# A change to a kernel

A Trainium2 kernel in Tile. Each change is traced through the code before it is run; then its result is given, and at the end why.

## The inputs

From the reference program:

~~~python
D_MODEL = 1024
BATCH = 1
SEQ = 2048
DEPTH = 1
GRID_W = 64
CTX_LEN = 256
D_LRU = 1024
LRU_HEADS = 16
LRU_HEAD_DIM = D_LRU // LRU_HEADS
CONV_WIDTH = 4
CONV_PAD = (2, 1)
LRU_C = 8.0
D_POOL = 512
POOL_WINDOWS = (2, 4, 8, 16)
POOL_GROUP = D_POOL // len(POOL_WINDOWS)
D_FF = 4 * D_MODEL
N_BRANCH = 2
D_IN = 2 * D_LRU + D_POOL + N_BRANCH * D_MODEL
IN_SPLITS = (D_LRU, 2 * D_LRU, 2 * D_LRU + D_POOL)
N_MOD = 6
EPS = 1e-6
kernel_name = "hybrid_rglru_pool_dit_block"
_drawn_inputs = setup_inputs
def setup_inputs(seed: int = 0) -> dict:
    key = jax.random.key(seed)
    ks = jax.random.split(key, 24)
    f32 = jnp.float32
    D, L_ = D_MODEL, DEPTH
    def nrm(k, shape, scale):
        return jax.random.normal(k, shape, f32) * scale
    u = jax.random.uniform(ks[15], (L_, 2, D_LRU), f32, minval=0.9, maxval=0.999)
    return {
        "x": nrm(ks[0], (BATCH, SEQ, D), 1.0),
        "c": nrm(ks[1], (BATCH, D), 1.0),
        "ctx": nrm(ks[2], (BATCH, CTX_LEN, D), 1.0),
        "c_ctx": nrm(ks[3], (D,), 1.0),
        "w_ada": nrm(ks[4], (L_, D, N_MOD * D), 0.5 * D ** -0.5),
        "b_ada": nrm(ks[5], (L_, N_MOD * D), 0.02),
        "norm1_g": 1.0 + nrm(ks[6], (L_, D), 0.05),
        "norm2_g": 1.0 + nrm(ks[7], (L_, D), 0.05),
        "w_in": nrm(ks[8], (L_, D, D_IN), D ** -0.5),
        "conv_w": nrm(ks[9], (L_, CONV_WIDTH, D_LRU), CONV_WIDTH ** -0.5),
        "conv_b": nrm(ks[10], (L_, D_LRU), 0.02),
        "lru_w_r": nrm(ks[11], (L_, 2, LRU_HEADS, LRU_HEAD_DIM, LRU_HEAD_DIM), LRU_HEAD_DIM ** -0.5),
        "lru_b_r": nrm(ks[12], (L_, 2, D_LRU), 0.02),
        "lru_w_i": nrm(ks[13], (L_, 2, LRU_HEADS, LRU_HEAD_DIM, LRU_HEAD_DIM), LRU_HEAD_DIM ** -0.5),
        "lru_b_i": nrm(ks[14], (L_, 2, D_LRU), 0.02),
        "lru_lambda": jnp.log(u) - jnp.log1p(-u),
        "w_lru_out": nrm(ks[16], (L_, D_LRU, D), D_LRU ** -0.5),
        "pool_w": nrm(ks[17], (L_, len(POOL_WINDOWS), POOL_GROUP, POOL_GROUP), POOL_GROUP ** -0.5),
        "pool_scale": 1.0 + nrm(ks[18], (L_, D_POOL), 0.1),
        "w_pool_out": nrm(ks[19], (L_, D_POOL, D), D_POOL ** -0.5),
        "w_o": nrm(ks[20], (L_, D, D), D ** -0.5),
        "mlp_w1": nrm(ks[21], (L_, D, D_FF), D ** -0.5),
        "mlp_w2": nrm(ks[22], (L_, D_FF, D), D_FF ** -0.5),
        "final_g": 1.0 + nrm(ks[23], (D,), 0.05),
    }
def setup_inputs(seed=0):
    import zlib
    import numpy as np
    out = dict(_drawn_inputs(seed))
    spreads = {}
    factors = {'ctx': 8.0,
     'c_ctx': 4.294,
     'norm1_g': 3.902,
     'conv_b': 5.538,
     'lru_b_r': 29.634,
     'lru_b_i': 24.97,
     'pool_scale': 3.932,
     'norm2_g': 8.0}
    for name, (base, spread) in spreads.items():
        noise = np.random.default_rng([zlib.crc32(name.encode()), seed]).standard_normal(out[name].shape)
        drawn = base * np.exp(spread * noise) if base else spread * noise
        out[name] = __import__('jax').numpy.asarray(drawn.astype(out[name].dtype))
    for name, factor in factors.items():
        out[name] = (out[name] * factor).astype(out[name].dtype)
    return out
~~~

## The kernel

This version passes the check below. Parts that the changes do not touch are left out, as marked.

~~~python
from contextlib import ExitStack
import concourse.bass as bass
import concourse.tile as tile
from concourse import mybir
from concourse._compat import with_exitstack
F32 = mybir.dt.float32
F16 = mybir.dt.float16
I32 = mybir.dt.int32
AF = mybir.ActivationFunctionType
OP = mybir.AluOpType
AX = mybir.AxisListType
PSUM = bass.MemoryType.PSUM
DRAM = bass.MemoryType.DRAM
ABSMAX = bass.bass_isa.ReduceOp.absmax
P = 128
D = 1024
KT = 8
NB = 4
BW = 512
T = 2048
TC = 256
CO = 2056
L = CO + TC
# ... lines 24 to 27 left out
VC = {}
# ... lines 29 to 34 left out
GW = (342, 342, 340)
GT = (0, 684, 1368)
GMAX = max(GW)
HB = 512
@with_exitstack
def block_kernel(ctx: ExitStack, tc: tile.TileContext, a):
    nc = tc.nc
    V, S, G, TE = nc.vector, nc.scalar, nc.gpsimd, nc.tensor
    def pool(name, bufs, **kw):
        return tc.tile_pool(name=name, bufs=bufs, **kw)
    ctx.enter_context(tc.manual_schedule(engines={mybir.EngineType.SP}))
    cp = ctx.enter_context(pool("const", 1))
    sm = ctx.enter_context(pool("small", 4))
# ... lines 48 to 53 stand in the diff
    def ptile():
        return psum.tile([P, BW], F32, name="mm")
    def mm3(ps, ws, xs):
        n = 3 * len(ws)
        c = 0
        for (wh, wl), (xh, xl) in zip(ws, xs):
# ... lines 60 to 62 left out
    def scale_of(m, k, up=14):
        with tc.high_priority(offset=PRIO):
            return scale_of_(m, k, up)
    def scale_of_(m, k, up):
        g = sm.tile([P, k], F32, name=f"sc_g{k}")
        G.partition_all_reduce(g, m, P, ABSMAX)
        e = sm.tile([P, k], I32, name=f"sc_e{k}")
        V.tensor_scalar(e, g.bitcast(I32), 0x7F800000, None, op0=OP.bitwise_and)
        inv = sm.tile([P, k], F32, name=f"sc_inv{k}", bufs=8 if k == 1 else 4)
# ... lines 72 to 75 left out
    def absmax(out, x):
        V.tensor_reduce(out, x, axis=AX.X, op=OP.max, apply_absolute_value=True)
    def split(hi, lo, x, s):
        S.activation(hi, x, AF.Copy, scale=s)
        V.scalar_tensor_tensor(lo, x, s, hi, op0=OP.mult, op1=OP.subtract)
    def mul_small(x, y, k, name):
        o = sm.tile([P, k], F32, name=name)
        V.tensor_scalar(o, x, y, None, op0=OP.mult)
        return o
    def prep(srcs, joint=False, w16=None):
        k = len(srcs)
        raws, m = [], sm.tile([P, k], F32, name=f"wm{k}")
        for i, src in enumerate(srcs):
# ... lines 89 to 93 left out
        if joint:
            mj = sm.tile([P, 1], F32, name="wmj")
            V.tensor_reduce(mj, m, axis=AX.X, op=OP.max)
            m = mj
        s, inv = scale_of(m, 1 if joint else k)
# ... lines 99 to 113 left out
    def vc(name):
        o, w = VC[name]
        return vec[:, o:o + w]
    def vcol(name, i):
        o, _ = VC[name]
        return vec[:, o + i:o + i + 1]
    sil = cp.tile([P, KT, 2], F32, name="sil")
    sg = cp.tile([P, 16], F32, name="sg")
# ... lines 122 to 131 left out
    V.tensor_scalar(sp_z, sp_e, 2.0, None, op0=OP.add)
    V.reciprocal(sp_z, sp_z)
    V.tensor_tensor(sp_z, sp_z, sp_e, op=OP.mult)
    sp_q = cp.tile([P, 16], F32, name="sp_q")
    V.tensor_tensor(sp_q, sp_z, sp_z, op=OP.mult)
    sp_h = cp.tile([P, 16], F32, name="sp_h")
    V.memset(sp_h, 2.0 / 21)
    for k in (19, 17, 15, 13, 11, 9, 7, 5, 3, 1):
        V.tensor_tensor(sp_h, sp_h, sp_q, op=OP.mult)
        V.tensor_scalar(sp_h, sp_h, 2.0 / k, None, op0=OP.add)
    V.tensor_tensor(sp_h, sp_h, sp_z, op=OP.mult)
    V.scalar_tensor_tensor(sp_h, nlam, 0.0, sp_h, op0=OP.max, op1=OP.add)
    nsp8 = cp.tile([P, 16], F32, name="nsp8")
    V.tensor_scalar(nsp8, sp_h, -8.0, None, op0=OP.mult)
    sp4 = cp.tile([P, 16], F32, name="sp4")
    V.tensor_scalar(sp4, sp_h, 4.0, None, op0=OP.mult)
    z_d = [dram.tile([P, T], F32, name=f"z{j}") for j in range(KT)]
    y_d = [dram.tile([P, T], F32, name=f"y{j}") for j in range(4)]
    s_d = [[dram.tile([P, T], F32, name=f"s{i}_{n}") for n in range(KT)] for i in range(2)]
# ... lines 151 to 162 stand in the diff
        out = []
        for h in range(2):
            t = slot([P, 4, w])
            nc.sync.dma_start(t, src[:, 4 * h:4 * h + 4, :])
            out.append(t)
        return out
    def rstd(total, w, rs):
        ps = psm.tile([P, BW], F32, name="sm")
        TE.matmul(ps[:, :w], ones, total, start=True, stop=True)
        S.activation(rs, ps[:, :w], AF.Sqrt, bias=eps, scale=1.0 / D)
        V.reciprocal(rs, rs)
        return rs
    def rstd_of(x, w, t_tile):
        acc = None
        for q in range(4):
# ... lines 178 to 181 left out
            else:
                acc = sq
# ... lines 184 to 201 left out
    def load_x(b):
        t = apool.tile([P, KT, BW], F32, name=f"A{b}")
        nc.sync.dma_start(t, a["xT"][b])
        xb.append(t)
    def norm_x(x, w, eng):
        t = slot([P, 4, BW])[:, :, :w]
        with tc.high_priority(offset=PRIO // 2):
# ... lines 209 to 213 left out
            rs = rstd(t[:, 0, :], w, t[:, 1, :])
# ... lines 215 to 222 left out
    fills = [(i, n) for i in range(2) for n in range(KT)]
    def fetch_fill(k):
        for f in fills[k:k + 1]:
            fetch(("f",) + f, a["w_gt"][8 * f[0] + f[1]])
# ... lines 227 to 244 left out
        with tc.high_priority(offset=PRIO):
# ... lines 246 to 251 left out
    def ada1_dve(wt, c):
        acc = slot([P, 512])
# ... lines 254 to 274 left out
    with tc.high_priority(offset=PRIO):
# ... lines 276 to 279 left out
    def affine(scale, shift, g, m, up=14):
        gm = cp.tile([P, KT], F32, name=f"gm{m}")
        V.scalar_tensor_tensor(gm, scale, 1.0, g, op0=OP.add, op1=OP.mult)
        bd = sm.tile([P, 2], F32, name="bd")
        absmax(bd[:, 0:1], gm)
        absmax(bd[:, 1:2], shift)
        V.scalar_tensor_tensor(bd[:, 0:1], bd[:, 0:1], 32.0, bd[:, 1:2], op0=OP.mult, op1=OP.add)
        s, inv = scale_of(bd[:, 0:1], 1, up)
        V.tensor_scalar(gm, gm, s, None, op0=OP.mult)
        sh = cp.tile([P, KT], F32, name=f"sh{m}")
        V.tensor_scalar(sh, shift, s, None, op0=OP.mult)
        iv = cp.tile([P, 1], F32, name=f"iv{m}")
        V.tensor_copy(iv, inv)
        return gm, sh, iv
    def aff1(c):
        return affine(mod1[:, 8:16, c], mod1[:, 0:8, c], vc("g1"), c)
    with tc.high_priority(offset=PRIO):
        aff = [aff1(0)]
    inv_h = aff[0][2]
    def make_h1(b):
        x, rs, sc = xs.pop(b)
# ... lines 301 to 304 left out
    def small_weights(src):
# ... lines 306 to 310 left out
        s, inv = scale_of(m, 1)
# ... lines 312 to 314 left out
    def ada_piece(q):
        acc = slot([P, D])
# ... lines 317 to 327 left out
        ps = psm.tile([P, BW], F32, name="sm")
# ... lines 329 to 333 left out
    class Fill:
        def __init__(self, tile_of=None):
            self.id = fills.pop(0)
            (self.w,), inv = wq.pop(("f",) + self.id)
            self.iv = mul_small(inv, inv_h, 1, "ivf")
            self.t = slot([P, T]) if tile_of is None else tile_of([P, T])
# ... lines 340 to 343 left out
        def evac(self, ps, b):
            S.activation(self.t[:, b * BW:b * BW + BW], ps, AF.Sigmoid, scale=self.iv)
        def store(self):
            nc.scalar.dma_start(s_d[self.id[0]][self.id[1]], self.t)
    def fill(tile_of=None):
# ... lines 349 to 354 stand in the diff
            self.j = j
            (self.w,), invw = wq.pop(("u", j))
            self.iv = sm.tile([P, 2], F32, name="ivu")
            V.tensor_tensor(self.iv[:, 0:1], invw, inv_h, op=OP.mult)
            self.invw = invw
            self.up = up = slot([P, UPL])
            G.memset(up[:, 0:2], 0.0)
            G.memset(up[:, 2 + T:2 + CO], 0.0)
            G.memset(up[:, 2 + L:UPL], 0.0)
# ... lines 364 to 378 left out
        def conv(self):
# ... lines 380 to 385 left out
            um = sm.tile([P, 1], F32, name="um")
            absmax(um, uc)
            su, invu = scale_of(um, 1)
            self.u16 = slot([P, 2, L], F16)
            split(self.u16[:, 0], self.u16[:, 1], uc, su)
            self.ivg = mul_small(invg, invu, 1, "ivg")
        def gates(self, between=()):
            j, uc, u16, g16 = self.j, self.uc, self.u16, self.g16
            self.RI = []
            rest = list(between)
            c = 0
            for d in range(2):
                R, I = slot([P, L]), slot([P, L])
                for o, w in BLK:
                    for i, dst in ((0, R), (1, I)):
                        ps = ptile()
                        wi = (2 * d + i) * 128
                        mm3(ps[:, :w], [(g16[:, 0, wi:wi + 128], g16[:, 1, wi:wi + 128])],
                            [(u16[:, 0, o:o + w], u16[:, 1, o:o + w])])
# ... lines 405 to 410 stand in the diff
                self.RI.append((R, I))
            for f in rest:
                f()
        def scans(self):
            j, RI = self.j, self.RI
            self.h = []
            for d in range(2):
                R, I = RI[d]
                Tt, A = slot([P, L]), slot([P, L])
                S.activation(Tt, R, AF.Tanh, scale=sp4[:, 8 * d + j:8 * d + j + 1])
                S.activation(A, R, AF.Exp, scale=nsp8[:, 8 * d + j:8 * d + j + 1])
                S.activation(R, Tt, AF.Sqrt)
                V.scalar_tensor_tensor(Tt, A, 1.0, Tt, op0=OP.add, op1=OP.mult)
                G.tensor_scalar(A, Tt, -1.0, 1.0, op0=OP.mult, op1=OP.add)
                V.scalar_tensor_tensor(R, A, 1.0, R, op0=OP.add, op1=OP.mult)
# ... lines 426 to 434 left out
        def gate(self):
            j = self.j
            (w,), invw = wq.pop(("g", j))
            iv = mul_small(invw, inv_h, 1, "ivp")
# ... lines 439 to 514 left out
    def spare(shape):
        return hcp.tile(shape, F32, name="hc")
    last = Fill(spare)
    fetch(("g", KT - 1), a["w_gl"][KT - 1])
    cur.gates([lambda b=b: last.block(b) for b in range(NB)])
# ... lines 520 to 524 left out
    def pool_sums(pi):
        (w,), invw = wq.pop(("p", pi))
        iv = mul_small(invw, inv_h, 1, "ivp")
# ... lines 528 to 536 left out
        lo, hi = 0, L
        for s in range(pi + 1):
            n = slot([P, L])
            if s == 0:
                lo, hi = 1, L
                V.tensor_tensor(n[:, lo:hi], c[:, lo - 1:hi - 1], c[:, lo:hi], op=OP.add)
            else:
                hs = 1 << (s - 1)
                lo, hi = lo + hs, hi - hs
# ... lines 546 to 549 left out
        V.tensor_tensor(m, m, rows(pt), op=OP.subtract)
        mf = m.rearrange("p r c -> p (r c)")
        mx = sm.tile([P, 1], F32, name="um")
        absmax(mx, mf)
        s, inv = scale_of(mx, 1)
        m16 = slot([P, 2, T], F16)
        split(m16[:, 0], m16[:, 1], mf, s)
        ivy = mul_small(inv, invpw, 1, "ivy")
        return m16, mul_small(ivy, vcol("ps", pi), 1, "ivy2")
    def pool_mix(pi, m16, iv):
        y = slot([P, T])
        wi = pi * 128
        for b in range(NB):
            ps = ptile()
            sl = slice(b * BW, b * BW + BW)
            mm3(ps, [(pw16[:, 0, wi:wi + 128], pw16[:, 1, wi:wi + 128])], [(m16[:, 0, sl], m16[:, 1, sl])])
            S.activation(y[:, sl], ps, AF.Copy, scale=iv)
        absmax(ymax[:, pi:pi + 1], y)
        nc.scalar.dma_start(y_d[pi], y)
    fetch(("p", 2), a["w_p"][2])
    cur.gate()
    pend = {3: pool_sums(3)}
# ... lines 572 to 579 stand in the diff
    pool_mix(2, *pend[2])
    fill(spare)
    fetch_fill(0)
    pend[0] = pool_sums(0)
# ... lines 584 to 684 stand in the diff
            self.ev, self.done, self.ps = ev, done, {}
        def product(self, n):
            ao, bo, bank = PROD[n]
            if bank not in self.ps:
                self.ps[bank] = ptile()[:, :self.w]
                first = True
            else:
                first = False
            ps = self.ps[bank]
            for k in range(self.m):
                ah, al = self.aop(ao, k)
                bh, bl = self.bop(bo, k)
                for i, (l, r) in enumerate(((ah, bh), (ah, bl), (al, bh))):
                    TE.matmul(ps, l, r, start=(first and k == 0 and i == 0),
                              stop=(k == self.m - 1 and i == 2),
                              skip_group_check=(bank != "Y"))
            self.ev(n, ps)
    pend = [None]
    def run(job):
        prev = pend[0]
        for who, n in ((job, 1), (prev, 3), (prev, 7), (job, 5), (job, 2), (prev, 4), (job, 6)):
            if who is not None:
                who.product(n)
# ... lines 708 to 764 stand in the diff
        o = sm.tile([P, 1], F32, name=name, bufs=6)
        V.tensor_tensor(o, x, y, op=OP.mult)
        return o
    def values(out, iv, then):
        e = {}
        def ev(n, ps):
            if n in (1, 5, 6):
                e[n] = e_tile(ps.shape[-1])
                S.activation(e[n], ps, AF.Copy, scale=iv)
            elif n == 4:
                o = out(1, 0) if out else e_tile(ps.shape[-1])
                S.activation(o, ps, AF.Copy, scale=iv)
                then(1, 0, o)
            else:
                of, (r, c) = {2: (1, (0, 0)), 7: (5, (1, 1)), 3: (6, (0, 1))}[n]
                o = out(r, c) if out else e[of]
                V.scalar_tensor_tensor(o, ps, iv, e[of], op0=OP.mult, op1=OP.add)
                then(r, c, o)
        return ev
    def sums(acc, cs):
        def ev(n, ps):
            for r, c in {1: [(0, 0)], 2: [(0, 0)], 3: [(0, 1)], 4: [(1, 0)], 5: [(1, 1)], 6: [(0, 1)], 7: [(1, 1)]}[n]:
                o = acc(r, c)
                V.scalar_tensor_tensor(o, ps, cs(r), o, op0=OP.mult, op1=OP.add)
        return ev
    def inv_of(kind, i):
        b = BASE[kind] + i
        return inv_u[:, b:b + 1]
    class Stage:
        def __init__(self, g):
# ... lines 795 to 839 stand in the diff
            w = self.w
            m = sm.tile([P, 1], F32, name="um")
            V.tensor_reduce(m, self.mx[:, :, 0], axis=AX.X, op=OP.max)
            s, inv = scale_of(m, 1, UP)
            self.inv_m = sm.tile([P, 1], F32, name="ivm")
            V.tensor_copy(self.inv_m, inv)
            self.mc = []
            fs = []
            for k in range(4):
                k0, k1 = self.mt[k], self.mt[k + 4]
                if k % 2 == 0:
                    f = f_tile(w)
                t = f[:, 3 * (k % 2):3 * (k % 2) + 3, :]
                b12 = k0[:, 1, :]
                sub(V, t[:, 1, :], k1[:, 1, :], b12)
# ... lines 855 to 890 stand in the diff
            return
        for c in range(2):
            e = e_tile(w)
            S.activation(e, x[:, c, :], AF.Square)
            G.tensor_tensor(acc[:, c, :], acc[:, c, :], e, op=OP.add)
    def root(acc, w):
        for c in range(2):
            ps = psm.tile([P, BW], F32, name="sm")[:, :w]
# ... lines 899 to 919 stand in the diff
        w = GW[g]
        rs = xm_tile(w)
        nc.sync.dma_start(rs, rs_d[g])
        h2[g] = []
        for k in range(4):
            f = f_tile(w)
            for n, sl in ((k, slice(0, 4, 3)), (k + 4, slice(1, 3))):
                x = f[:, sl, :]
                nc.sync.dma_start(x, x1_d[g][:, n, :].rearrange("p (c t) -> p c t", c=2))
                V.scalar_tensor_tensor(x, x, aff2[0][:, n:n + 1], rs, op0=OP.mult, op1=OP.mult)
                S.activation(x, x, AF.Identity, bias=aff2[1][:, n:n + 1])
            t_sums(V, f[:, 0, :], f[:, 1, :], f[:, 2, :], f[:, 3, :], f)
            c = c_tile()
            for lo, hi in ((0, 4), (4, 7)):
# ... lines 934 to 939 stand in the diff
            t = xm_tile(GW[g])
            nc.sync.dma_start(t, x1_d[g][:, n, :].rearrange("p (c t) -> p c t", c=2))
            x1[g].append(t)
# ... lines 943 to 949 stand in the diff
            if "f" not in box:
                box["f"] = f_tile(w)
                fs.append(box["f"])
            return box["f"][:, {(0, 0): 0, (1, 0): 1, (1, 1): 2, (0, 1): 3}[r, c], :]
        def done():
            f = box["f"]
            S.activation(f[:, 0:4, :], f[:, 0:4, :], AF.Relu)
            S.activation(f[:, 0:4, :], f[:, 0:4, :], AF.Square, accum_out=ss[:, q % 2:q % 2 + 1])
# ... lines 958 to 964 stand in the diff
        def then():
            m = sm.tile([P, 1], F32, name="um")
            V.tensor_reduce(m, ss, axis=AX.X, op=OP.max)
            s, inv = scale_of(m, 1, UP)
# ... lines 969 to 992 stand in the diff
        box = {}
        def after(nq):
            if nq == 0:
                box["acc"] = xm_tile(w)
            for r in range(2):
                square_sum(box["acc"], x1[g][nq + 4 * r], w, nq == 0 and r == 0)
            if nq == 3:
                root(box["acc"], w)
                for n in range(KT):
                    x = x1[g][n]
# ... lines 1003 to 1012 stand in the diff
                load_x1(g)
# ... lines 1014 to 1020 stand in the diff
def _tiles(w, cols):
    k, n = w.shape[0] // P, cols[1] - cols[0]
    return w[:, cols[0]:cols[1]].reshape(k, P, n).transpose(1, 0, 2).reshape(P, k * n)
def layout(i):
    import numpy as np
# ... lines 1026 to 1032 left out
    o["vec"] = cat([col(g["c"][0]), col(g["c_ctx"]), col(g["b_ada"][0]), col(g["norm1_g"][0]), col(g["norm2_g"][0]),
                    col(g["final_g"]), col(g["conv_w"][0]), col(g["conv_b"][0]), col(g["lru_b_r"][0]),
                    col(g["lru_b_i"][0]), col(g["lru_lambda"][0]), col(g["pool_scale"][0])], axis=1)
# ... lines 1036 to 1043 left out
    cols = lambda w, o, n: np.stack([tl(w, o + 128 * i) for i in range(n)])
# ... lines 1045 to 1073 left out
~~~

## The check

Each version is built for the chip and then run in the instruction-level simulator with its race detector on. The run must end, and the outputs must be finite and agree with the reference within bounds. A version can fail by a data race, a semaphore race, a deadlock, NaN or inf, wrong values, a read of memory that it has not written, or a refusal by the build. The simulator fills memory that was never written with NaN and refuses most reads of bytes that still belong to an earlier tile. Tile gives a tile its slot at its first write; tiles of one tag take their slots in the order in which the code first writes them, while other ready work may be reordered; a deadlock over slots is found when the kernel is built. The race detector takes semaphore waits and drains, with what follows from them, as order. Queue order serves between TensorE's matmuls and transposes, except in the row-tile case below; on another engine it does not order a compute instruction's write after an earlier compute instruction's read, whatever the distance. It also counts as data races, when nothing orders them, two engines on one PSUM bank and 32-partition quadrant, reads included; two matmuls from different row tiles of one tiling mode into one bank and quadrant; and two Pool instructions in which different Q7 cores both read or both write the same 16 partitions, the cores being counted from each operand's start partition. A wait on an engine's compute instruction covers its earlier compute instructions. Most reads of SBUF or PSUM bytes last written under another tensor's name are refused, padding included.

## Change 1, to the kernel above

~~~diff
--- before.py
+++ after.py
@@ -48,6 +48,8 @@
     p1 = ExitStack()
     apool = p1.enter_context(pool("apool", 1))
     ring = p1.enter_context(pool("ring", 4))
+    hcp = p1.enter_context(pool("hcp", 1, reuse_waits="tile"))
+    prep1 = p1.enter_context(pool("prep1", 1, reuse_waits="tile"))
     psum = ctx.enter_context(pool("psum", 7, space=PSUM))
     psm = ctx.enter_context(pool("psmall", 1, space=PSUM))
     dram = ctx.enter_context(pool("dram", 1, space=DRAM))
@@ -151,12 +153,91 @@
     zmax = cp.tile([P, KT], F32, name="zmax")
     ymax = cp.tile([P, 4], F32, name="ymax")
     mod2 = cp.tile([P, 4, KT], F32, name="mod2")
+    UP = 12
+    inv_u = cp.tile([P, 44], F32, name="inv_u")
+    BASE = {"po": 0, "lo": 4, "wo": 8, "w1": 12, "w2": 28}
+    stash = {}
+    def sub(e, o, x, y):
+        e.tensor_tensor(o, x, y, op=OP.subtract)
+    def unit_sources(kind, i):
+        if kind == "w2":
+            p, h = i // 2, i % 2
+            out = []
+            for k in range(2):
+                for c in range(2):
+                    src = a["w2"][2 * (2 * p + k) + c].rearrange("p (r n) -> p r n", r=2)[:, :, h * 256:h * 256 + 256]
+                    cols = slice(k * 256, k * 256 + 256)
+                    if c == 0:
+                        out.append((slice(0, 4, 3), cols, src))
+                    else:
+                        out.append((slice(1, 3), cols, src))
+            return out
+        name, n0, n1 = {"po": ("w_po", i, i + 4), "lo": ("w_lo", i, i + 4), "wo": ("w_o", i, i + 4),
+                        "w1": ("w1", 2 * i, 2 * i + 1)}[kind]
+        wd = 256 if kind == "po" else HB
+        c = slice(0, wd)
+        src0 = a[name][n0].rearrange("p (s c) -> p s c", s=2)
+        src1 = a[name][n1].rearrange("p (s c) -> p s c", s=2)
+        return [(slice(0, 2), c, src0), (slice(3, 1, -1), c, src1)]
+    prep_order = [(k, i) for k in ("po", "lo", "wo") for i in range(4)]
+    for q in range(9):
+        if q < 8:
+            prep_order += [("w1", 2 * q), ("w1", 2 * q + 1)]
+        if q:
+            prep_order += [("w2", 2 * q - 2), ("w2", 2 * q - 1)]
+    prep_pool = [prep1, 1]
+    busy = [False]
+    def prepare():
+        for kind, i in prep_order:
+            wd = 256 if kind == "po" else HB
+            pp, nb = prep_pool
+            busy[0] = True
+            r = pp.tile([P, 4, HB], F32, name="praw")[:, :, :wd]
+            for sl, c, src in unit_sources(kind, i):
+                if sl.step == -1:
+                    for n, k in ((3, 0), (2, 1)):
+                        nc.sync.dma_start(r[:, n, c], src[:, k, :])
+                else:
+                    nc.sync.dma_start(r[:, sl, c], src)
+            yield
+            m = sm.tile([P, 2], F32, name="wm2")
+            junk = pp.tile([P, 2, 7, 128], F16, name="pout", bufs=nb)
+            for h in range(2):
+                S.activation(junk.rearrange("p h o c -> p (h o c)")[:, :2 * wd], r[:, 2 * h:2 * h + 2, :],
+                             AF.Abs, accum_out=m[:, h:h + 1])
+            mj = sm.tile([P, 1], F32, name="wmj")
+            V.tensor_reduce(mj, m, axis=AX.X, op=OP.max)
+            s, inv = scale_of(mj, 1, UP)
+            su = sm.tile([P, 1], F32, name="su")
+            V.tensor_copy(su, s)
+            V.tensor_copy(inv_u[:, BASE[kind] + i:BASE[kind] + i + 1], inv)
+            t = dram.tile([P, 2, 7, wd], F16, name=f"st_{kind}{i}")
+            yield
+            for c0 in range(0, wd, 128):
+                c = slice(c0, c0 + 128)
+                f = pp.tile([P, 3, 128], F32, name="psum", bufs=nb)
+                u = pp.tile([P, 2, 7, 128], F16, name="pout", bufs=nb)
+                sub(G, f[:, 1, :], r[:, 0, c], r[:, 3, c])
+                G.tensor_tensor(r[:, 3, c], r[:, 3, c], r[:, 2, c], op=OP.add)
+                sub(G, f[:, 0, :], r[:, 3, c], r[:, 0, c])
+                sub(G, f[:, 2, :], r[:, 1, c], f[:, 0, :])
+                for x, lo, hi in ((r[:, :, c], 0, 4), (f, 4, 7)):
+                    S.activation(u[:, 0, lo:hi, :], x, AF.Copy, scale=su)
+                    V.scalar_tensor_tensor(u[:, 1, lo:hi, :], x, su, u[:, 0, lo:hi, :], op0=OP.mult, op1=OP.subtract)
+                nc.scalar.dma_start(t[:, :, :, c], u)
+                if c0 + 128 == wd:
+                    stash[(kind, i)] = t
+                    busy[0] = False
+                yield
+    prep_steps = prepare()
+    def tick(n=1):
+        for _ in range(n):
+            next(prep_steps, None)
     st = ExitStack()
-    i1 = st.enter_context(pool("icnt", 1))
+    i1 = st.enter_context(pool("icnt", 1, side="right"))
     icnt = i1.tile([P, 5, 64], F32, name="icnt")
     nc.sync.dma_start(icnt, a["icnt"])
-    slots = st.enter_context(pool("slots", 10, reuse_waits="tile"))
-    hcp = st.enter_context(pool("hcp", 1, reuse_waits="tile"))
+    slots = st.enter_context(pool("slots", 10, reuse_waits="tile", side="right"))
     def slot(shape, dt=F32):
         return slots.tile(shape, dt, name="slot")
     def load_x(src, w, sizes=4):
@@ -349,6 +430,7 @@
         f = Fill(tile_of)
         for b in range(NB):
             f.block(b)
+            tick()
         f.store()
     class Lru:
         def __init__(self, j):
@@ -405,6 +487,7 @@
                         S.activation(dst[:, o:o + w], ps[:, :w], AF.Sigmoid,
                                      bias=vcol("br" if i == 0 else "bi", 8 * d + j), scale=self.ivg)
                     c += 1
+                    tick()
                     if c % 2 == 0 and rest:
                         rest.pop(0)()
                 G.tensor_tensor(I, I, uc, op=OP.mult)
@@ -572,8 +655,6 @@
     fetch_fill(0)
     fetch(("p", 1), a["w_p"][1])
     pend[2] = pool_sums(2)
-    fill(spare)
-    fetch_fill(0)
     fetch(("p", 0), a["w_p"][0])
     pool_mix(3, *pend[3])
     pend[1] = pool_sums(1)
@@ -584,101 +665,88 @@
     pool_mix(1, *pend[1])
     fill(spare)
     fetch_fill(0)
+    fetch_fill(1)
     pool_mix(0, *pend[0])
-    while fills:
-        fill(spare)
     st.close()
+    st = ExitStack()
+    cpl = st.enter_context(pool("C", 8, reuse_waits="tile", side="right"))
+    fpl = st.enter_context(pool("F", 2, reuse_waits="tile", side="right"))
+    def c_tile():
+        return cpl.tile([P, 2, 7, GMAX], F16, name="C")
+    def f_tile(w):
+        return fpl.tile([P, 7, GMAX], F32, name="F")[:, :, :w]
+    def t_sums(e, b11, b21, b22, b12, f):
+        sub(e, f[:, 5, :], b22, b12)
+        sub(e, f[:, 3, :], b12, b11)
+        sub(e, f[:, 4, :], b22, f[:, 3, :])
+        sub(e, f[:, 6, :], b21, f[:, 4, :])
+    def split_f(f, s, w, cuts=((0, 4), (4, 7))):
+        c = c_tile()
+        for lo, hi in cuts:
+            S.activation(c[:, 0, lo:hi, :w], f[:, lo:hi, :], AF.Copy, scale=s)
+            V.scalar_tensor_tensor(c[:, 1, lo:hi, :w], f[:, lo:hi, :], s, c[:, 0, lo:hi, :w],
+                                   op0=OP.mult, op1=OP.subtract)
+        return c
+    def joint_scale(maxes, n):
+        m = sm.tile([P, 1], F32, name="um")
+        absmax(m, maxes)
+        s, inv = scale_of(m, 1, UP)
+        ks = cp.tile([P, 2], F32, name=f"ivk{n}")
+        V.tensor_copy(ks[:, 0:1], s)
+        V.tensor_copy(ks[:, 1:2], inv)
+        return ks[:, 0:1], ks[:, 1:2]
+    def from_dram(srcs, half, g, s, k):
+        w, t0 = GW[g], GT[g]
+        f = f_tile(w)
+        for src, sl in ((srcs[k], slice(0, 4, 3)), (srcs[k + half], slice(1, 3))):
+            nc.sync.dma_start(f[:, sl, :], src[:, t0:t0 + 2 * w].rearrange("p (c t) -> p c t", c=2))
+        t_sums(G, f[:, 0, :], f[:, 1, :], f[:, 2, :], f[:, 3, :], f)
+        return split_f(f, s, w)
+    aff2 = affine(mod2[:, 2, :], mod2[:, 1, :], vc("g2"), 2, UP)
+    inv_h2 = aff2[2]
+    s_z, inv_z = joint_scale(zmax, KT)
+    s_y, inv_y = joint_scale(ymax, 4)
+    y_0 = [from_dram(y_d, 2, 0, s_y, k) for k in range(2)]
+    z_0 = [from_dram(z_d, 4, 0, s_z, k) for k in range(4)]
+    fill(spare)
+    fill(spare)
+    while busy[0]:
+        tick()
     p1.close()
-    st = ExitStack()
-    xmp = st.enter_context(pool("xm", 12, reuse_waits="tile"))
+    print("units prepared before the second half", len(stash))
+    xmp = st.enter_context(pool("xm", 15, reuse_waits="tile"))
     wup = st.enter_context(pool("wu", 4, reuse_waits="tile"))
-    rawp = st.enter_context(pool("raw7", 2, reuse_waits="tile"))
-    cpl = st.enter_context(pool("C", 8, reuse_waits="tile"))
-    fpl = st.enter_context(pool("F", 2, reuse_waits="tile"))
     epl = st.enter_context(pool("E", 5, reuse_waits="tile"))
-    UP = 12
-    def sub(e, o, x, y):
-        e.tensor_tensor(o, x, y, op=OP.subtract)
+    prep_pool[:] = [st.enter_context(pool("prep2", 1, reuse_waits="tile")), 2]
     def xm_tile(w):
         return xmp.tile([P, 2, GMAX], F32, name="xm")[:, :, :w]
     def e_tile(w):
         return epl.tile([P, GMAX], F32, name="E")[:, :w]
-    inv_u = cp.tile([P, 40], F32, name="inv_u")
-    stash = {}
     units = {}
-    def unit_sources(kind, i):
-        if kind == "po":
-            return [(slice(0, 2), a["w_po"][i]), (slice(2, 4), a["w_po"][i + 4])]
-        if kind == "lo":
-            return [(slice(0, 2), a["w_lo"][i]), (slice(2, 4), a["w_lo"][i + 4])]
-        if kind == "wo":
-            return [(slice(0, 2), a["w_o"][i]), (slice(2, 4), a["w_o"][i + 4])]
-        if kind == "w1":
-            return [(slice(0, 2), a["w1"][2 * i]), (slice(2, 4), a["w1"][2 * i + 1])]
-        return [(slice(0, 4, 2), a["w2"][2 * i]), (slice(1, 4, 2), a["w2"][2 * i + 1])]
-    BASE = {"po": 0, "lo": 4, "wo": 8, "w1": 12, "w2": 28}
-    def prep_units(keys, keep):
-        wd = 256 if keys[0][0] == "po" else HB
-        m = sm.tile([P, 2], F32, name="wm2")[:, :len(keys)]
-        rs, us = [], []
-        for k, (kind, i) in enumerate(keys):
-            r = rawp.tile([P, 7, HB], F32, name="raw7")[:, :, :wd]
-            for sl, src in unit_sources(kind, i):
-                nc.sync.dma_start(r[:, sl, :], src.rearrange("p (s c) -> p s c", s=2))
-            rs.append(r)
-            u = wup.tile([P, 2, 7, HB], F16, name="wu")
-            units[(kind, i)] = u
-            us.append(u[:, :, :, :wd])
-        for k, (r, u) in enumerate(zip(rs, us)):
-            S.activation(u[:, 0, 0:4, :], r[:, 0:4, :], AF.Abs, accum_out=m[:, k:k + 1])
-            sub(G, r[:, 5, :], r[:, 0, :], r[:, 2, :])
-            G.tensor_tensor(r[:, 2, :], r[:, 2, :], r[:, 3, :], op=OP.add)
-            sub(G, r[:, 4, :], r[:, 2, :], r[:, 0, :])
-            sub(G, r[:, 6, :], r[:, 1, :], r[:, 4, :])
-        if len(keys) > 1:
-            mj = sm.tile([P, 1], F32, name="wmj")
-            V.tensor_reduce(mj, m, axis=AX.X, op=OP.max)
-            m = mj
-        s, inv = scale_of(m, 1, UP)
-        for (kind, i), r, u in zip(keys, rs, us):
-            b = BASE[kind] + (i // 2 if kind == "w2" else i)
-            if kind != "w2" or i % 2 == 0:
-                V.tensor_copy(inv_u[:, b:b + 1], inv)
-            for sl in (slice(0, 4), slice(4, 7)):
-                S.activation(u[:, 0, sl, :], r[:, sl, :], AF.Copy, scale=s)
-                V.scalar_tensor_tensor(u[:, 1, sl, :], r[:, sl, :], s, u[:, 0, sl, :], op0=OP.mult, op1=OP.subtract)
-            if keep:
-                t = dram.tile([P, 2, 7, wd], F16, name=f"st_{kind}{i}")
-                nc.scalar.dma_start(t, u)
-                stash[(kind, i)] = t
-    def load_units(keys):
-        for kind, i in keys:
+    order = []
+    for k, g in (("po", 0), ("lo", 0), ("po", 1), ("wo", 0), ("lo", 1), ("po", 2), ("wo", 1), ("lo", 2), ("w1", 0), ("wo", 2)):
+        order += [(g, (k, i)) for i in range(2 if k == "w1" else 4)]
+    for n in range(25):
+        g, q = n // 8, n % 8
+        if 0 < n < 24:
+            order += [(g, ("w1", 2 * q)), (g, ("w1", 2 * q + 1))]
+        if n:
+            g, q = (n - 1) // 8, (n - 1) % 8
+            order += [(g, ("w2", 2 * q)), (g, ("w2", 2 * q + 1))]
+    place = {k: n for n, k in enumerate(order)}
+    ahead = [0]
+    def ensure(g, key):
+        upto = min(place[(g, key)] + 2, len(order) - 1)
+        while ahead[0] <= upto:
+            kind, i = k = order[ahead[0]][1]
+            while k not in stash:
+                tick()
             wd = 256 if kind == "po" else HB
             u = wup.tile([P, 2, 7, HB], F16, name="wu")
-            nc.sync.dma_start(u[:, :, :, :wd], stash[(kind, i)])
-            units[(kind, i)] = u
-    order = []
-    for g in range(3):
-        order += [(g, [(k, i)]) for k in ("po", "lo", "wo") for i in range(4)]
-    for n in range(25):
-        g, q = n // 8, n % 8
-        if n < 24:
-            order += [(g, [("w1", 2 * q)]), (g, [("w1", 2 * q + 1)])]
-        if n:
-            g, q = (n - 1) // 8, (n - 1) % 8
-            order.append((g, [("w2", 2 * q), ("w2", 2 * q + 1)]))
-    place = {(g, k): n for n, (g, ks) in enumerate(order) for k in ks}
-    ahead = [0]
-    def ensure(g, key, more):
-        upto = min(place[(g, key)] + more, len(order) - 1)
-        while ahead[0] <= upto:
-            g_, ks = order[ahead[0]]
-            if g_ == 0:
-                prep_units(ks, True)
-            else:
-                load_units(ks)
+            nc.sync.dma_start(u[:, :, :, :wd], stash[k])
+            units[k] = u
             ahead[0] += 1
-    PROD = {1: (0, 0, "X"), 2: (1, 1, "Y"), 3: (6, 2, "Z"), 4: (3, 6, "X"), 5: (2, 3, "Z"), 6: (4, 4, "X"), 7: (5, 5, "X")}
+    PROD = {1: (0, 0, "X"), 2: (1, 1, "Y"), 3: (6, 2, "Z"), 4: (2, 6, "X"), 5: (3, 3, "Z"), 6: (4, 4, "X"), 7: (5, 5, "X")}
     class Job:
         def __init__(self, aop, bop, m, w, ev, done=None):
             self.aop, self.bop, self.m, self.w = aop, bop, m, w
@@ -708,57 +776,16 @@
                 if n == 4 and who.done:
                     who.done()
         pend[0] = job
-    def weights(keys, lo, wd):
-        us = [units[k] for k in keys]
+    def weights(key, first=0, step=128):
+        u = units[key]
         def aop(o, k):
-            if len(us) > 1:
-                u, c = us[k], lo
-            else:
-                u, c = us[0], lo + k * 128
+            c = first + k * step
             return u[:, 0, o, c:c + 128], u[:, 1, o, c:c + 128]
         return aop
     def acts(cs, w):
         def bop(o, k):
             return cs[k][:, 0, o, :w], cs[k][:, 1, o, :w]
         return bop
-    def c_tile():
-        return cpl.tile([P, 2, 7, GMAX], F16, name="C")
-    def f_tile(w):
-        return fpl.tile([P, 7, GMAX], F32, name="F")[:, :, :w]
-    def t_sums(e, b11, b21, b22, b12, f):
-        sub(e, f[:, 5, :], b22, b12)
-        sub(e, f[:, 3, :], b12, b11)
-        sub(e, f[:, 4, :], b22, f[:, 3, :])
-        sub(e, f[:, 6, :], b21, f[:, 4, :])
-    def split_f(f, s, w, cuts=((0, 4), (4, 7))):
-        c = c_tile()
-        for lo, hi in cuts:
-            S.activation(c[:, 0, lo:hi, :w], f[:, lo:hi, :], AF.Copy, scale=s)
-            V.scalar_tensor_tensor(c[:, 1, lo:hi, :w], f[:, lo:hi, :], s, c[:, 0, lo:hi, :w],
-                                   op0=OP.mult, op1=OP.subtract)
-        return c
-    def joint_scale(maxes, n):
-        m = sm.tile([P, 1], F32, name="um")
-        absmax(m, maxes)
-        s, inv = scale_of(m, 1, UP)
-        ks = cp.tile([P, 2], F32, name=f"ivk{n}")
-        V.tensor_copy(ks[:, 0:1], s)
-        V.tensor_copy(ks[:, 1:2], inv)
-        return ks[:, 0:1], ks[:, 1:2]
-    def from_dram(srcs, half, g, s):
-        w, t0 = GW[g], GT[g]
-        out = []
-        for k in range(half):
-            f = f_tile(w)
-            for src, sl in ((srcs[k], slice(0, 4, 3)), (srcs[k + half], slice(1, 3))):
-                nc.sync.dma_start(f[:, sl, :], src[:, t0:t0 + 2 * w].rearrange("p (c t) -> p c t", c=2))
-            t_sums(G, f[:, 0, :], f[:, 1, :], f[:, 2, :], f[:, 3, :], f)
-            out.append(split_f(f, s, w))
-        return out
-    aff2 = affine(mod2[:, 2, :], mod2[:, 1, :], vc("g2"), 2, UP)
-    inv_h2 = aff2[2]
-    s_y, inv_y = joint_scale(ymax, 4)
-    s_z, inv_z = joint_scale(zmax, KT)
     x1_d = [dram.tile([P, KT, 2 * GW[g]], F32, name=f"x1_{g}") for g in range(3)]
     rs_d = [dram.tile([P, 2, GW[g]], F32, name=f"rs_{g}") for g in range(3)]
     def small(x, y, name):
@@ -795,45 +822,43 @@
             self.g, self.w = g, GW[g]
             self.mt, self.x1 = {}, {}
             self.mx = sm.tile([P, KT, 2], F32, name="mx", bufs=2)
-        def load_y(self):
-            self.y = from_dram(y_d, 2, self.g, s_y)
-        def load_z(self):
-            self.z = from_dram(z_d, 4, self.g, s_z)
+            self.y, self.z = [], []
+        def load_y(self, k):
+            self.y.append(from_dram(y_d, 2, self.g, s_y, k))
+        def load_z(self, k):
+            self.z.append(from_dram(z_d, 4, self.g, s_z, k))
         def gates(self, which, n, t):
             t0 = GT[self.g]
             nc.sync.dma_start(t, s_d[which][n][:, t0:t0 + 2 * self.w].rearrange("p (c t) -> p c t", c=2))
-        def po(self):
-            for i in range(4):
-                ensure(self.g, ("po", i), 2)
-                for n in (i, i + 4):
-                    self.mt[n] = xm_tile(self.w)
-                    self.gates(1, n, self.mt[n])
-                def then(r, c, t, i=i):
-                    m = self.mt[i + 4 * r][:, c, :]
-                    G.tensor_tensor(m, m, t, op=OP.mult)
-                iv = small(inv_of("po", i), inv_y, "ivj")
-                run(Job(weights([("po", i)], 0, 256), acts(self.y, self.w), 2, self.w, values(None, iv, then)))
-        def lo(self):
-            for i in range(4):
-                ensure(self.g, ("lo", i), 2)
-                s = {}
+        def po(self, i):
+            ensure(self.g, ("po", i))
+            for n in (i, i + 4):
+                self.mt[n] = xm_tile(self.w)
+                self.gates(1, n, self.mt[n])
+            def then(r, c, t):
+                m = self.mt[i + 4 * r][:, c, :]
+                G.tensor_tensor(m, m, t, op=OP.mult)
+            iv = small(inv_of("po", i), inv_y, "ivj")
+            run(Job(weights(("po", i)), acts(self.y, self.w), 2, self.w, values(None, iv, then)))
+        def lo(self, i):
+            ensure(self.g, ("lo", i))
+            s = {}
+            for r in range(2):
+                s[r] = xm_tile(self.w)
+                self.gates(0, i + 4 * r, s[r])
+            def then(r, c, t):
+                m = self.mt[i + 4 * r][:, c, :]
+                G.tensor_tensor(t, t, s[r][:, c, :], op=OP.mult)
+                G.tensor_tensor(m, m, t, op=OP.add)
+            def done():
                 for r in range(2):
-                    s[r] = xm_tile(self.w)
-                    self.gates(0, i + 4 * r, s[r])
-                def then(r, c, t, s=s, i=i):
-                    m = self.mt[i + 4 * r][:, c, :]
-                    G.tensor_tensor(t, t, s[r][:, c, :], op=OP.mult)
-                    G.tensor_tensor(m, m, t, op=OP.add)
-                def done(i=i, s=s):
-                    for r in range(2):
-                        n = i + 4 * r
-                        junk = s[r]
-                        S.activation(junk, self.mt[n], AF.Abs, accum_out=self.mx[:, n, 0:1])
-                iv = small(inv_of("lo", i), inv_z, "ivj")
-                run(Job(weights([("lo", i)], 0, HB), acts(self.z, self.w), 4, self.w, values(None, iv, then), done=done))
-        def load_x(self):
+                    n = i + 4 * r
+                    S.activation(s[r], self.mt[n], AF.Abs, accum_out=self.mx[:, n, 0:1])
+            iv = small(inv_of("lo", i), inv_z, "ivj")
+            run(Job(weights(("lo", i)), acts(self.z, self.w), 4, self.w, values(None, iv, then), done=done))
+        def load_x(self, i):
             w, t0 = self.w, GT[self.g]
-            for n in (0, 4, 1, 5, 2, 6, 3, 7):
+            for n in (i, i + 4):
                 self.x1[n] = xm_tile(w)
                 nc.sync.dma_start(self.x1[n], a["xR"][:, n, t0:t0 + 2 * w].rearrange("p (c t) -> p c t", c=2))
         def merged(self):
@@ -855,36 +880,34 @@
                 sub(V, b12, b12, k0[:, 0, :])
                 sub(V, t[:, 0, :], k1[:, 1, :], b12)
                 sub(V, t[:, 2, :], k1[:, 0, :], t[:, 0, :])
-                fs.append(t)
-                self.mc.append(c_tile())
-            for part in range(4):
-                for k in range(4):
-                    c = self.mc[k]
-                    x, lo, hi = ((self.mt[k][:, 0:1, :], 0, 1), (self.mt[k][:, 1:2, :], 3, 4),
-                                 (self.mt[k + 4], 1, 3), (fs[k], 4, 7))[part]
-                    S.activation(c[:, 0, lo:hi, :w], x, AF.Copy, scale=s)
-                    V.scalar_tensor_tensor(c[:, 1, lo:hi, :w], x, s, c[:, 0, lo:hi, :w], op0=OP.mult, op1=OP.subtract)
-        def wo(self):
-            cs = sm.tile([P, 4, KT], F32, name="cso")
-            for i in range(4):
-                ensure(self.g, ("wo", i), 2)
-                iv = small(inv_of("wo", i), self.inv_m, "ivj")
-                V.tensor_scalar(cs[:, i, :], mod2[:, 0, :], iv, None, op0=OP.mult)
-                def acc(r, c, i=i):
-                    return self.x1[i + 4 * r][:, c, :]
-                def sc(r, i=i):
-                    return cs[:, i, i + 4 * r:i + 4 * r + 1]
-                def done(i=i):
-                    if i == 0:
-                        self.acc = xm_tile(self.w)
-                    for r in range(2):
-                        n = i + 4 * r
-                        nc.scalar.dma_start(x1_d[self.g][:, n, :], self.x1[n])
-                        square_sum(self.acc, self.x1[n], self.w, i == 0 and r == 0)
-                    if i == 3:
-                        root(self.acc, self.w)
-                        nc.scalar.dma_start(rs_d[self.g], self.acc)
-                run(Job(weights([("wo", i)], 0, HB), acts(self.mc, self.w), 4, self.w, sums(acc, sc), done=done))
+                c = c_tile()
+                self.mc.append(c)
+                for x, lo, hi in ((k0, 0, None), (k1, 1, 3), (t, 4, 7)):
+                    o = slice(0, 4, 3) if hi is None else slice(lo, hi)
+                    S.activation(c[:, 0, o, :w], x, AF.Copy, scale=s)
+                    V.scalar_tensor_tensor(c[:, 1, o, :w], x, s, c[:, 0, o, :w], op0=OP.mult, op1=OP.subtract)
+                yield
+        def wo(self, i):
+            if i == 0:
+                self.cs = sm.tile([P, 4, KT], F32, name="cso", bufs=2)
+            ensure(self.g, ("wo", i))
+            iv = small(inv_of("wo", i), self.inv_m, "ivj")
+            V.tensor_scalar(self.cs[:, i, :], mod2[:, 0, :], iv, None, op0=OP.mult)
+            def acc(r, c):
+                return self.x1[i + 4 * r][:, c, :]
+            def sc(r):
+                return self.cs[:, i, i + 4 * r:i + 4 * r + 1]
+            def done():
+                if i == 0:
+                    self.acc = xm_tile(self.w)
+                for r in range(2):
+                    n = i + 4 * r
+                    nc.scalar.dma_start(x1_d[self.g][:, n, :], self.x1[n])
+                    square_sum(self.acc, self.x1[n], self.w, i == 0 and r == 0)
+                if i == 3:
+                    root(self.acc, self.w)
+                    nc.scalar.dma_start(rs_d[self.g], self.acc)
+            run(Job(weights(("wo", i)), acts(self.mc, self.w), 4, self.w, sums(acc, sc), done=done))
     def square_sum(acc, x, w, first):
         if first:
             S.activation(acc, x, AF.Square)
@@ -899,21 +922,6 @@
             TE.matmul(ps, ones, acc[:, c, :], start=True, stop=True)
             S.activation(acc[:, c, :], ps, AF.Sqrt, bias=eps, scale=1.0 / D)
             V.reciprocal(acc[:, c, :], acc[:, c, :])
-    stages = [Stage(g) for g in range(3)]
-    stages[0].load_y()
-    stages[0].load_z()
-    for g in range(3):
-        sg = stages[g]
-        sg.po()
-        sg.lo()
-        sg.load_x()
-        run(None)
-        sg.merged()
-        if g < 2:
-            stages[g + 1].load_y()
-            stages[g + 1].load_z()
-        sg.wo()
-    run(None)
     h2 = {}
     x1 = {}
     def make_h2(g):
@@ -934,6 +942,7 @@
                 S.activation(c[:, 0, lo:hi, :w], f[:, lo:hi, :], AF.Copy)
                 sub(V, c[:, 1, lo:hi, :w], f[:, lo:hi, :], c[:, 0, lo:hi, :w])
             h2[g].append(c)
+            yield
     def load_x1(g):
         x1[g] = []
         for n in range(KT):
@@ -943,7 +952,7 @@
     hid = {}
     def m1_job(g, q, fs, ss, then):
         w = GW[g]
-        ensure(g, ("w1", q), 2)
+        ensure(g, ("w1", q))
         iv = small(inv_of("w1", q), inv_h2, "ivj")
         box = {}
         def out(r, c):
@@ -958,7 +967,7 @@
             t_sums(V, f[:, 0, :], f[:, 1, :], f[:, 2, :], f[:, 3, :], f)
             if then:
                 then()
-        return Job(weights([("w1", q)], 0, HB), acts(h2[g], w), 4, w, values(out, iv, lambda r, c, o: None), done=done)
+        return Job(weights(("w1", q)), acts(h2[g], w), 4, w, values(out, iv, lambda r, c, o: None), done=done)
     def m1(g, p):
         fs = []
         ss = sm.tile([P, 2], F32, name="ss")
@@ -969,24 +978,24 @@
             ih = sm.tile([P, 1], F32, name="ih")
             V.tensor_copy(ih, inv)
             hid[g, p] = [split_f(f, s, GW[g]) for f in fs], ih
-        run(m1_job(g, 2 * p, fs, ss, None))
-        run(m1_job(g, 2 * p + 1, fs, ss, then))
+        return [lambda: run(m1_job(g, 2 * p, fs, ss, None)), lambda: run(m1_job(g, 2 * p + 1, fs, ss, then))]
     def m2(g, p, after=None):
         w = GW[g]
-        cs = None
+        h = ih = cs = None
         for nq in range(4):
-            keys = [("w2", 2 * p), ("w2", 2 * p + 1)]
-            ensure(g, keys[0], 2)
+            key = ("w2", 2 * p + nq // 2)
+            ensure(g, key)
             if nq == 0:
                 h, ih = hid.pop((g, p))
-                iv = small(inv_of("w2", p), ih, "ivj")
+            if nq % 2 == 0:
+                iv = small(inv_of(*key), ih, "ivj")
                 cs = sm.tile([P, KT], F32, name="cs2")
                 V.tensor_scalar(cs, mod2[:, 3, :], iv, None, op0=OP.mult)
             def acc(r, c, nq=nq):
                 return x1[g][nq + 4 * r][:, c, :]
-            def sc(r, nq=nq):
+            def sc(r, nq=nq, cs=cs):
                 return cs[:, nq + 4 * r:nq + 4 * r + 1]
-            run(Job(weights(keys, nq * 128, HB), acts(h, w), 2, w, sums(acc, sc),
+            run(Job(weights(key, nq % 2 * 128, 256), acts(h, w), 2, w, sums(acc, sc),
                     done=(lambda nq=nq: after(nq)) if after else None))
     def finisher(g):
         w, t0 = GW[g], GT[g]
@@ -1003,10 +1012,45 @@
                     V.scalar_tensor_tensor(x, x, vcol("fg", n), box["acc"], op0=OP.mult, op1=OP.mult)
                     nc.scalar.dma_start(a["out"][:, n, t0:t0 + 2 * w].rearrange("p (c t) -> p c t", c=2), x)
         return after
-    make_h2(0)
+    def drain(it, n=1):
+        for _ in range(n):
+            next(it, None)
+    stages = [Stage(g) for g in range(3)]
+    stages[0].y, stages[0].z = y_0, z_0
+    for i in range(4):
+        stages[0].po(i)
+    for g in range(3):
+        sg = stages[g]
+        nx = stages[g + 1] if g < 2 else None
+        if g == 2:
+            h20 = make_h2(0)
+        for i in range(4):
+            sg.lo(i)
+            if nx and i < 2:
+                nx.load_y(i)
+            if g == 2:
+                drain(h20)
+            tick(2)
+        between = [lambda i=i: nx.po(i) for i in range(4)] if nx else m1(0, 0)
+        mg = sg.merged()
+        for n, f in enumerate(between):
+            f()
+            drain(mg, 1 if nx else 4)
+            if n == len(between) - 1:
+                sg.load_x(0)
+            tick(1)
+        for i in range(4):
+            if i < 3:
+                sg.load_x(i + 1)
+            sg.wo(i)
+            if nx:
+                nx.load_z(i)
+            tick(2)
     for g in range(3):
         for p in range(8):
-            m1(g, p)
+            if g or p:
+                for f in m1(g, p):
+                    f()
             if p == 0 and g:
                 m2(g - 1, 7, finisher(g - 1))
             if p == 1:
@@ -1014,7 +1058,9 @@
             if p:
                 m2(g, p - 1)
                 if p == 7 and g < 2:
-                    make_h2(g + 1)
+                    drain(make_h2(g + 1), 4)
+            if g == 0:
+                tick(4)
     m2(2, 7, finisher(2))
     run(None)
     st.close()
~~~

### Trace

1. The diff in order.
   - Pools: `hcp` moves to `p1`; `prep1` is new (tags `praw`, `pout`, `psum`, one buffer each).
   - Preparation: `inv_u` grows to 44 columns. `unit_sources` orders slots 0..3 differently, and generator `prepare` writes DRAM tiles `st_*`. `icnt` and `slots` go to the right side.
   - Ticks are added in `fill` and `gates`.
   - Fills: one mid-pool `fill(spare)` pair goes; `fetch_fill(1)` is added; the last two fills run after `st.close()`.
   - C (8) and F (2) open on the right; xm is now 15; `raw7` becomes `prep2`.
   - `order`, `ensure`, `PROD[4]` and `PROD[5]`, and `weights` change.
   - `Stage`, `merged`, `make_h2` and `m1` are interleaved, and `m2` takes half-width w2 units.

2. Do slots and products agree? For w1/po/lo/wo, `(slice(0, 2), c, src0)` gives slot 0 = A11 and slot 1 = A12. The reversed slice goes through `((3, 0), (2, 1))`, so slot 3 = A21 and slot 2 = A22. Then f1 = A11-A21 (slot 5), r3 = A21+A22 = S1, f0 = S1-A11 (slot 4) and f2 = A12-f0 (slot 6). Before, S1 lay in slot 2 and A22 in slot 3. `4: (2, 6)` and `5: (3, 3)` follow that exchange, and the B index stays. The algebra holds.

3. Are the w2 columns right? Unit i has p = i//2, h = i%2. Source `2 * (2 * p + k) + c` at p=0 gives 0,1 for k=0 and 2,3 for k=1, the old chunks. c=0 goes to slots 0 and 3 (A11, A21), c=1 to slots 1 and 2 (A12, A22). `weights(key, nq % 2 * 128, 256)` for nq=3 reads unit 2p+1 at 128 and 384, which are source columns 384..511 of both chunks. The last inverse column is 28+15 = 43 of 44. Each unit has its own scale, and `cs` is rebuilt at nq=0 and 2 and bound by `cs=cs`. The values agree.

4. Is every prepared byte written before it is read? po: `range(0, 256, 128)` fills both pieces of a 256-wide tile, and `ensure` loads 256 columns. Others take four pieces. `stash` is set after the last piece's DMA is in code. Matmuls on po read c ≤ 128+128. `junk` is only written: 2*512 = 1024 of 1792 elements. Its output is flat while the input is `[P, 2, wd]`; counts match (512 for po), but whether the builder demands equal shapes is not printed. That remains a small doubt.

5. Are the engines legal? G works on SBUF only, and accumulates r3 after f1 has read it. PSUM evacuations stay on S and V. All DMAs touch SBUF or DRAM. The Trainium skill's PSUM page bars GpSimd and DMA from PSUM, and no new operand breaks that.

6. Fills: do the fetches match? The removed pair leaves one more fill at the end. After the printed `fill(spare)`, `fetch_fill(0)` and `fetch_fill(1)` fetch `fills[0]` and `fills[1]`, and two fills follow. `s_d` is complete before the first `po`. Fill's own left-out lines (340-343) cannot be judged. `z_d`, `y_d`, `zmax` and `ymax` are finished before `joint_scale`.

7. Does a prep tile outlive `p1.close()`? `busy` is True from `praw` until the last piece, and `while busy[0]: tick()` ends at that yield. The next iteration rereads `prep_pool`, which is then prep2. Closed.

8. Space in the second half, slot padding left out: xm 15*2736 = 41040, wu 57344, E 6840, prep2 8192+7168+3072 = 18432, C 76608, F 19152; total 219416 bytes. Before: 32832+57344+28672+76608+19152+6840 = 221448. The new sum is smaller. The first half grows by 13312 for prep1; its total depends on left-out lines.

9. xm slots: 8 mt, plus 2 s for lo(0) and 2 for lo(1) = 12. With next po(i) adding 2 and each merged step releasing 2, it stays at 10 or less after the lo tiles go. load_x(0),(1),(2) bring 14; `acc` in wo(1)'s run makes 15; x1[0] and x1[4] release, giving 13; load_x(3) gives 15. wo(3)'s run leaves 11, and the next lo(0) peaks at 13. At g=2, rs gives 13. It fits exactly.

10. C slots: z 4 + next y 2 = 6; mc 4 + y 2 = 6; mc 4 + next z 4 = 8. At g=2, z 4 + h2 4 = 8, then h2 4 + mc 4 = 8. During wo(0)'s run, `then()` of m1(0,1)'s job asks for two more: ten against eight. Is it a cycle? The mc tiles are released by wo(3)'s matmuls, issued in code inside the first run of m1(0,1). They need wu loads, x1 tiles and PSUM, none of them C or F. The two held F tiles delay only the next job's F write; its products 1, 5 and 2 occupy its own three PSUM tiles, six with the previous job, of seven. SP loads between them (x, units, praw) do not use C or F. So the split waits and then proceeds; no cycle.

11. F at that point: job 0's f in one slot, merged's two f tiles in turn in the other, then job 1's f. Merged's C slots come from z, freed in job 0's run. Closed.

12. wu: `ensure` at place n loads n+2, whose slot was n-2's, finished in run n-1; pending n-1, n, n+1, n+2 make four. `order` po0, lo0, po1, wo0, lo1, po2, wo1, lo2, w1 (two), wo2 equals the call order, and later w1, w2 match the p loop. `while k not in stash` ends, since preparation follows the same need.

13. Prep on the manually ordered SP: a praw load waits for the previous unit's compute, all earlier in code. `inv` and `s` are copied at once, so the shared scale tags gain no long-held tile. DMAs into `st_*` on one queue are read on another; the Trainium skill's DMA page says only the full completion count orders them, and Tile places that wait on the tile `t`.

14. `merged` per k: sub updates k0[:, 1] to T1 before it is split to slot 3; slot 0 takes k0[:, 0], slots 1:3 take k1, and 4:7 take t. These are the old contents.

15. Weighing: no fault is found. The riskiest new access is the C write of `split_f` in `then()`, beyond eight live tiles; it is closed by wo(3) freeing mc without needing C or F. Residual risk lies in first-half space, the flat `junk` view and left-out lines. The forecast is that it passes.

Verdict before the run: it passes the check (chance of passing: 73 in 100).

### Result

The version passed the check.

## Why change 1 passed

A near version deadlocked:

~~~text
DeadlockException: Deadlock detected!
Tile F_12681 (needed by I-12682, InstTensorTensor from kernel.py::161) is waiting for a slot of tag 'F' (without tag= or offset=, a tile's tag is its name) of pool 'F' (bufs=2); all of that tag's slots are held by F_12500, F_12646.
Tile mm_13064 (needed by I-13065, InstMatmult from kernel.py::766) is waiting for a slot of tag 'mm' (without tag= or offset=, a tile's tag is its name) of pool 'psum' (bufs=7); all of that tag's slots are held by mm_12736, mm_12776, mm_12790, mm_12889, mm_12929, mm_12943, mm_13024.
If the tiles on a line above must be live at the same time, raise bufs= for their tag or give some of them another tag.
[cut]
~~~

From that version to this one:

~~~diff
--- before.py
+++ after.py
@@ -1036,5 +1036,5 @@
         for n, f in enumerate(between):
             f()
-            drain(mg, 1 if nx else 2)
+            drain(mg, 1 if nx else 4)
             if n == len(between) - 1:
                 sg.load_x(0)
~~~

The tightest point is the g == 2 stretch, where `between = m1(0, 0)` shares the two F slots with `merged()`. `drain(mg, 1 if nx else 4)` runs all four merged steps after the first m1 job. That job's hidden tile holds one F slot, and merged's two tiles pass through the other in turn. The second job's hidden tile is first written after them. Merged's four C tiles reuse the z slots freed when `lo(3)` finishes inside the first job's run.

With 2, steps k = 2 and 3 follow the second job. By then both F slots hold hidden tiles (likely `F_12500` and `F_12646`), and merged's first write of its second F tile, a `sub` InstTensorTensor, waits. Those tiles are freed by `split_f` in `then()`, which follows the second job's product 4. That product stands in code inside `wo(0)`'s run, and the C tiles of `split_f` are first written in code after merged's `mc[2]` and `mc[3]`, so they take their slots after them. `split_f` therefore waits on merged's `mc[2]` and `mc[3]`, and merged's step k = 2 waits on `split_f` for its F slot. The message names this F wait and a full `mm` tag, which likely shows matmuls piling up behind it.

The deciding rule is one that the check states: tiles of one tag are first written, and so take their slots, in code order. The message adds that both F slots were held. The near version is never built, so nothing reaches a chip.

The trace in hindsight. The forecast was right. Step 11 decided it: job 0's tile, merged's two in turn, then job 1's. It gives the right order but never quotes the 4 in `drain(mg, 1 if nx else 4)`, which makes it true, so the closest risk was closed without its cause. Step 10 has a false label: "`then()` of m1(0,1)'s job" is the second job of `m1(0, 0)`. Its count of ten C tiles, four h2, four mc and two hidden, is right. Step 15 ranks that C wait as the riskiest; the message of the near version names F. Step 6 left Fill's unseen lines open and step 4 the flat `junk` view; the pass settles that both build and run in the simulator. The first-half space doubt is also settled for the build.

To carry over. When generator steps are interleaved with jobs that share a small tile tag, list first writes in code order, and for each held slot check that its release does not need a tile that is first written, in code order of its own tag, after one that needs the waiting tile.
